# A change to a kernel

A Trainium2 kernel in raw Bass. Each change is traced through the code before it is run; then its result is given, and at the end why.

## The inputs

From the reference program:

~~~python
D_MODEL = 1024
BATCH = 1
SEQ = 512
DEPTH = 2
HEAD_DIM = 64
A_Q_HEADS = 8
A_KV_HEADS = 2
WINDOW = 128
ROPE_DIM = HEAD_DIM // 4
ROPE_THETA = 500000.0
B_HEADS = 4
B_DK = 64
B_DV = 64
C_HEADS = 4
C_DK = 64
C_DV = 64
CONV_WIDTH = 4
CHUNK = 64
D_FF = -(-8 * D_MODEL // (3 * 256)) * 256
D_MIX = A_Q_HEADS * HEAD_DIM + B_HEADS * B_DV + C_HEADS * C_DV
C_CONV_CH = C_HEADS * (2 * C_DK + C_DV)
IN_SIZES = (A_Q_HEADS * HEAD_DIM, A_KV_HEADS * HEAD_DIM, A_KV_HEADS * HEAD_DIM,
            B_HEADS * B_DK, B_HEADS * B_DK, B_HEADS * B_DV, B_HEADS * B_DV,
            C_CONV_CH, C_HEADS * C_DV, C_HEADS, C_HEADS)
D_IN = sum(IN_SIZES)
NORM_EPS = 1e-6
GRID_W = 64
CTX_LEN = 256
A_HEADS = 8
A_HEAD_DIM = 64
ROPE_THETA_2 = 10000.0
Q_BLOCK = 128
B_HEAD_DIM = 128
B_CHUNK = 128
B_CONV = 3
POOL_WINDOWS = (2, 4, 8, 16)
POOL_GROUP = D_MODEL // 4
N_EXPERTS = 16
EC_FACTOR = 2
D_EXPERT = 1024
A_Q = A_HEADS * A_HEAD_DIM
A_KV = A_KV_HEADS * A_HEAD_DIM
def setup_inputs(seed=0):
    out = dict(first_inputs(seed))
    for name, value in second_inputs(seed + 1).items():
        if name != "x":
            out[name + "_2"] = value
    return out
def setup_inputs(seed=0):
    import zlib
    import numpy as np
    out = dict(_drawn_inputs(seed))
    spreads = {}
    factors = {'attn_q_norm': 8.0,
     'attn_k_norm': 8.0,
     'attn_sinks': 8.0,
     'hgrn_out_norm': 5.556,
     'gdn_out_norm': 7.043,
     'ctx_2': 3.091,
     'g_norm1_2': 8.0,
     'g_norm2_2': 6.673,
     'g_qnorm_2': 8.0,
     'g_knorm_2': 8.0,
     'g_hnorm_2': 8.0,
     'g_final_2': 2.965}
    for name, (base, spread) in spreads.items():
        noise = np.random.default_rng([zlib.crc32(name.encode()), seed]).standard_normal(out[name].shape)
        drawn = base * np.exp(spread * noise) if base else spread * noise
        out[name] = __import__('jax').numpy.asarray(drawn.astype(out[name].dtype))
    for name, factor in factors.items():
        out[name] = (out[name] * factor).astype(out[name].dtype)
    return out
~~~

## The kernel

This version passes the check below. Parts that the changes do not touch are left out, as marked.

~~~python
from contextlib import ExitStack
import numpy as np
import concourse.bass as bass
from concourse import mybir
ALU = mybir.AluOpType
ACT = mybir.ActivationFunctionType
F32 = mybir.dt.float32
I32 = mybir.dt.int32
F32R = mybir.dt.float32r
AX = mybir.AxisListType
P = 128
D = 1024
KB = D // P
T = 512
NT = T // P
TC = 256
# ... lines 17 to 19 left out
E = 16
# ... lines 21 to 24 left out
H1 = 4
LEVELS = (64, 32, 16, 8, 4, 2, 1)
# ... lines 27 to 41 left out
def constants():
# ... lines 43 to 69 left out
    half = 8
# ... lines 71 to 74 left out
    first = {}
# ... lines 76 to 79 left out
    delta = row + P - kj
# ... lines 81 to 97 left out
def packed(tables):
    at, n = {}, 0
    for name, a in tables.items():
        at[name] = (n, n + a.shape[1])
# ... lines 102 to 141 left out
        self.weights, self.layer, self.v, self.cond, self.to = weights, layer, v, cond, to
        self.bias = f"ada_b{layer}" if weights == "ada_w" else f"b_mod{layer}"
PLANS = {
# ... lines 145 to 237 left out
def build(nc, args, out, par):
    a = args
    general, first_t, even_t, pool_t = (packed(t)[1] for t in constants())
    with ExitStack() as ctx:
        sizes = {"ring": RING * PANEL, "consts": general["freq"][1], "stage_tables": pool_t["count16"][1],
                 "params": par["final"][1], "x": KB * T, "h": KB * T, "mix": KB * T, "proj": 23 * T, "work": 15 * T,
# ... lines 244 to 250 left out
        x, h, mix = (plain[n].rearrange("p (k t) -> p k t", k=KB) for n in ("x", "h", "mix"))
        proj_all, work, small = (plain[n] for n in ("proj", "work", "small"))
        proj = proj_all[:, :].rearrange("p (k t) -> p k t", k=23)
        ps = ctx.enter_context(nc.psum_tensor("ps", [P, 8, 512], F32))
# ... lines 255 to 261 left out
        def param(name, k=None):
            lo, hi = par[name]
            return params[:, lo:hi] if k is None else params[:, lo + k:lo + k + 1]
        def cut(buffer, start, size, **shape):
            v = buffer[:, start:start + size]
            if not shape:
                return v
            names_ = " ".join(shape)
            return v.rearrange(f"p ({names_}) -> p {names_}", **shape)
        cond = cut(small, 0, 8 * 8, v=8, k=8)
# ... lines 272 to 279 stand in the diff
        def two(buffer, at):
            return cut(buffer, at, 2 * T, b=2, t=T)
        def four(buffer, at):
            return cut(buffer, at, 4 * T, h=4, t=T)
        hbuf = h.rearrange("p k t -> p (k t)")
        sq, rstd = two(work, 1024), two(work, 2048)
        cos_t, sin_t = work[:, 0:T], work[:, T:2 * T]
        rope_a, rope_b = two(work, 3072), two(work, 4096)
        gn_sq, gn_rstd = sq, rstd
        krep = work[:, 5120:5120 + 2 * 640].rearrange("p (g t) -> p g t", g=2)
        prob = hbuf[:, 0:2048].rearrange("p (i n k) -> p i n k", i=2, n=4)
        probT = cut(hbuf, 2048, 1024, j=8, q=P)
        vtok, w_tok = cut(hbuf, 3072, 512, n=4, f=P), cut(work, 0, 2048, n=4, f=T)
        positions = work[:, 7168:7680].bitcast(I32)
        trig_a, trig_k = work[:, 4096:4608], work[:, 4608:5120]
        conv_dst = two(work, 3072)
        in_sq, in_rstd, rope_tmp = two(work, 3072), proj[:, 10:12, :], work[:, 7168:7680]
        log_f = two(work, 4096)
        b_cum, b_e, b_d = (two(hbuf, 1024 * i) for i in range(3))
        b_q, b_k = (two(hbuf, 3072), two(work, 5632)), (two(work, 0), two(work, 6656))
        b_at = four(work, 1024)
        b_vt, b_kdt = cut(work, 3072, 1024, c=4, f=256), cut(work, 4096, 1024, c=4, f=256)
        b_s, b_tmp = cut(work, 5120, 256, b=2, e=P), cut(work, 5376, 256, b=2, e=P)
        g_A, g_T, g_Y = (four(work, 2048 * i) for i in range(3))
        g_X = four(proj_all, 2048)
        g_vt, g_kdt = cut(proj_all, 4096, 1024, c=4, f=256), cut(proj_all, 5120, 1024, c=4, f=256)
# ... lines 306 to 309 left out
        g_s = cut(work, 7168, 256, b=2, e=P)
# ... lines 311 to 317 stand in the diff
        e_sq, e_rstd, c_sq = two(proj_all, 14 * T), two(proj_all, 16 * T), cut(proj_all, 10 * T, 2048, k=KB, t=TC)
        c_rstd = cut(proj_all, 18 * T, T, b=2, t=TC)
        e_dst, c_dst = two(proj_all, 16 * T), cut(proj_all, 2 * T, T, b=2, t=TC)
        e_in_sq, e_in_rstd = e_dst, two(proj_all, 14 * T)
        def ctx_proj(i):
            if 2 <= i < 8:
                return work[:, 6144 + (i - 2) * TC:6144 + (i - 1) * TC]
            if i in (1, 10):
                return {1: proj_all[:, 22 * T:22 * T + TC], 10: proj_all[:, 5 * T:5 * T + TC]}[i]
            at = even_t["mask_b"][1] + {0: 0, 8: 1, 9: 2}[i] * TC
            return stage_tables[:, at:at + TC]
        e_krep, e_vtok = cut(hbuf, 0, 1536, g=2, t=768), cut(hbuf, 1536, 768, j=6, f=P)
        e_prob, e_probT = cut(work, 0, 1536, i=2, k=768), cut(work, 1536, 1536, i=2, j=6, q=P)
        e_tok = cut(work, 3072, 2048, n=4, f=T)
        m_kt, m_vt = cut(hbuf, 0, 3072, j=6, f=T), cut(work, 0, 3072, j=6, f=T)
        m_wT, m_z = cut(hbuf, 3072, 1024, i=8, t=P), cut(work, 3072, 1024, i=8, e=P)
        m_h = cut(work, 4096, 2048, j=4, f=T)
        m_wt_raw, m_kw, m_tmp = (cut(proj_all, 1024 * i, 1024, i=8, t=P) for i in range(3))
        m_raw = stats[:, 336:432]
        m_ig, m_lf, m_b, m_a, m_tot = (cut(stats, 96 + 48 * i, 48, d=2, n=24) for i in range(5))
        (m_n, m_prev, m_M, m_end, m_neg, m_wi, m_floor, m_ws, m_dec, m_rs, m_rm, m_am, m_u, m_v) = (
            stats[:, 336 + 8 * i:344 + 8 * i] for i in range(14))
        r_aff, r_gt, r_eq, r_sel, r_slot, r_tmp = (cut(stats, 64 * i, 64, n=4, e=E) for i in range(6))
        r_top, r_need, r_max, r_thr = stats[:, 384:392], stats[:, 392:408], stats[:, 408:412], stats[:, 412:428]
        r_affT, r_thr_rows = two(work, 6144), work[:, 7168:7296]
        h_tok, sel = cut(mixflat, 0, 4096, n=4, f=D), cut(work, 0, 4096, n=4, c=D)
        r_pg, x_sel, e_act = work[:, 6144:7168], cut(work, 4096, 1024, k=KB, c=P), work[:, 5120:6144]
        r_pgT, y_store = cut(hbuf, 0, 4096, i=8, t=T), cut(proj_all, 0, 8192, i=8, d=D)
        e_actT, e_tmp = cut(proj_all, 8192, 1024, k=KB, c=P), proj_all[:, 9216:10240]
# ... lines 347 to 406 left out
        def ff_high(k):
            if 4 <= k < 20:
                return (mix if k < 12 else h)[:, (k - 4) % 8, :]
            at = {0: 4096, 1: 4608, 2: 0, 3: 512, 20: 3072, 21: 3584}[k]
            return work[:, at:at + T]
        def even_block(s):
            n, at, width = even_blocks[s]
# ... lines 414 to 421 left out
        def make_link(eng, name):
            count = [0]
            def link(ins):
                count[0] += 1
                ins.then_inc(sem[name], 1)
# ... lines 427 to 438 left out
        def _(pe):
            due = Due(sem)
            at, free, splits = [0], [0], [0]
            def mm(o, lhsT, rhs, start, stop, signal=None, **kw):
                i = pe.matmul(o, lhsT, rhs, start=start, stop=stop, **kw)
                if signal:
                    i.then_inc(sem[signal], 1)
                elif free[0]:
                    i.then_inc(sem["panel_used"], free[0])
                    free[0] = 0
# ... lines 449 to 452 left out
            def turn(o, i, signal=None, n=P):
                t = pe.transpose(o, i, ident[0:n, 0:n])
                if signal:
                    t.then_inc(sem[signal], 1)
# ... lines 457 to 466 left out
            def modulation(name):
                plan = PLANS[name]
                pe.wait_ge(*due("cond"))
# ... lines 470 to 484 left out
            def mod_columns(i):
                pe.wait_ge(*due("mod_sb"))
                if i >= 2:
                    pe.wait_ge(*due("mod_ready"))
# ... lines 489 to 496 left out
            def late_vector(plan, i):
                if i >= 2:
                    pe.wait_ge(*due("mod_ready"))
# ... lines 500 to 509 left out
            def late_turn(i):
                pe.wait_ge(*due("mod_sb"))
# ... lines 512 to 533 left out
            def project_in():
# ... lines 535 to 543 left out
                for i, b in enumerate(PROJ_ORDER):
                    width = P if b < 22 else 8
                    at_ = next(blocks for blocks in PROJ_PANELS if b in blocks).index(b)
                    if at_ == 0:
                        if i:
                            free[0] += 1
# ... lines 550 to 553 left out
                    for k in range(KB):
                        if i == 0:
                            pe.wait_ge(*due("lo"))
                        mm3(ps[0:width, i % 4, :], (w[0][:, k, s], w[1][:, k, s]), (mix[:, k, :], h[:, k, :]),
# ... lines 558 to 564 left out
                free[0] += 1
# ... lines 566 to 568 left out
            def head_norm(n):
                for b in range(n):
# ... lines 571 to 595 stand in the diff
                    turn(ps[:, 7, n * P:n * P + P], proj[:, 5, n * P:n * P + P], "vt" if n == NT - 1 else None)
                pe.wait_ge(*due("krep_sb", 2))
# ... lines 598 to 607 left out
                def turns(hd):
                    pe.wait_ge(*due("pexp"))
                    for n in range(NT):
                        for j in range(2):
                            turn(ps[:, 4 + n // 2, (n % 2 * 2 + j) * P:(n % 2 * 2 + j) * P + P],
# ... lines 613 to 624 left out
                for hd in range(8):
                    if hd < 6:
# ... lines 627 to 642 stand in the diff
                for b in range(4):
                    for n in range(NT):
                        turn(ps[:, b, n * P:n * P + P], v[:, n, b * P:b * P + P], "att" if n == NT - 1 else None)
            def chunk_turns(src, n, banks, signal):
                for b in range(n):
# ... lines 648 to 671 stand in the diff
                    pe.wait_ge(*due("b_state"))
                    cs = slice(c * P, c * P + P)
                    for b in range(2):
                        for s in range(2):
                            r = slice(s * 64, s * 64 + 64)
                            mm(ps[r, b, cs], b_s[:, b, r], b_e[:, b, cs], True, False)
                            mm(ps[r, b, cs], b_vt[:, c, b * P + s * 64:b * P + s * 64 + 64], b_at[:, 2 * b + s, cs],
                               False, True)
                    if c < NT - 1:
                        for b in range(2):
# ... lines 682 to 691 stand in the diff
                for hd in range(H1):
# ... lines 693 to 698 stand in the diff
                    for c in range(NT):
                        mm(ps[:, hd, c * P:c * P + P], g_beta[:, hd * 4 + c:hd * 4 + c + 1].to_broadcast([P, P]),
# ... lines 701 to 703 left out
                for n in range(2):
                    if n == 0:
                        pe.wait_ge(*due("g_kb"))
                    for hd in range(H1):
# ... lines 708 to 710 left out
                            pe.wait_ge(*due("g_acc"))
                        for c in range(NT):
# ... lines 713 to 722 stand in the diff
                    for half in range(2):
                        pe.wait_ge(*due("g_al"))
                        for hd in (2 * half, 2 * half + 1):
# ... lines 726 to 729 left out
                    for half in range(2):
                        for hd in (2 * half, 2 * half + 1):
                            pe.wait_ge(*due("g_x_sb"))
                        for hd in (2 * half, 2 * half + 1):
                            if half:
                                pe.wait_ge(*due("g_yt"))
                            for c in range(NT):
                                cs = slice(c * P, c * P + P)
# ... lines 738 to 743 stand in the diff
                                for c in range(NT):
                                    cs = slice(c * P, c * P + P)
# ... lines 746 to 750 left out
                for c in range(NT):
# ... lines 752 to 756 left out
                    for hd in range(H1):
                        mm(ps[:, 1, hd * 64:hd * 64 + 64], g_Y[:, hd, cs], g_rhs[:, hd * 64:hd * 64 + 64],
                           True, True, "g_vn" if hd == H1 - 1 else None)
# ... lines 760 to 764 left out
                            mm(ps[r, 2 + b, cs], g_vnew[:, b * P + s * 64:b * P + s * 64 + 64], g_qk[:, 2 * b + s, cs],
                               False, True)
# ... lines 767 to 772 stand in the diff
                        pe.wait_ge(*due("ff", 2))
                    for s in range(2):
                        w = halved_panel()
                        for j in range(2):
                            for k in range(KB):
                                if jj == s == j == 0:
                                    pe.wait_ge(*due("lo"))
                                mm3(ps[:, jj % 2 * 4 + 2 * s + j, :], (w[0][:, k, j * P:j * P + P], w[1][:, k, j * P:j * P + P]),
                                    (mix[:, k, :], h[:, k, :]), k == 0, k == KB - 1, "gu" if k == KB - 1 else None)
                        free[0] += 1
                pe.wait_ge(*due("ff", 2))
                for half in range(2):
                    if half:
                        pe.wait_ge(*due("ff", 2))
                    for k0 in range(0, FB, 4):
                        w = halved_panel()
                        for k in range(k0, min(k0 + 4, FB)):
                            if half == 0:
                                pe.wait_ge(*due("lo"))
                            for m in range(4):
                                s = slice(m * P, m * P + P)
                                mm3(ps[:, 4 - 4 * half + m, :], (w[0][:, k - k0, s], w[1][:, k - k0, s]),
                                    (ff_high(k), proj[:, k, :]), k == 0, k == FB - 1, "down" if k == FB - 1 else None,
                                    "half_used" if m == 3 and k in (k0 + 3, FB - 1) else None)
                        free[0] += 1
# ... lines 798 to 800 left out
            def project_even():
                plan = PLANS["even"]
# ... lines 803 to 812 left out
                for i, b in enumerate(EVEN_ORDER):
# ... lines 814 to 842 left out
                    if i == 13:
                        pe.wait_ge(*due("mod_ready", 2))
# ... lines 845 to 862 left out
            def attention():
# ... lines 864 to 877 left out
                def turns(i):
                    if i >= 2:
                        pe.wait_ge(*due("mixed"))
                    bank = 4 + i % 2 * 2
# ... lines 882 to 957 left out
            def experts(l):
# ... lines 959 to 964 left out
                plan = PLANS["moe"] if l == 0 else ()
# ... lines 966 to 1036 left out
                if plan:
                    pe.wait_ge(*due("mod_ready", 2))
                gather(0)
                for p in range(8):
# ... lines 1041 to 1054 left out
                    for k in range(KB):
                        turn(ps[:, k // 4, k % 4 * P:k % 4 * P + P], e_act[:, k * P:k * P + P], "aT" if k == KB - 1 else None)
# ... lines 1057 to 1063 left out
            def pooling():
# ... lines 1065 to 1071 left out
                free[0] += 1
            def layer(l):
                norm()
                due("h", KB)
                project_in()
# ... lines 1077 to 1087 stand in the diff
                project_halved(8, (h, mix), signal="y", used="y_used")
# ... lines 1089 to 1096 left out
            for l in range(2):
                layer(l)
            def moe_layer(l):
                barrier()
                norm()
                if l == 0:
                    pe.wait_ge(*due("cond"))
                    for i in range(2):
                        late_vector(PLANS["moe"], i)
# ... lines 1106 to 1110 left out
            def even_layer():
                norm(e_sq)
                norm(c_sq, 5)
                pe.wait_ge(*due("cond"))
                for i in range(2):
                    late_vector(PLANS["even"], i)
# ... lines 1117 to 1137 left out
        def _(act):
# ... lines 1139 to 1144 left out
            def to(signal, ins):
                ins.then_inc(sem[signal], 1)
# ... lines 1147 to 1168 left out
            def late_row(i):
                act.wait_ge(*due("mod_row"))
                if i >= 2:
                    act.wait_ge(*due("mod_tr"))
# ... lines 1173 to 1177 left out
            def mod_row(i):
                act.wait_ge(*due("mod_row"))
                if i >= 2:
                    act.wait_ge(*due("mod_tr"))
                to("mod_sb", f(mod_rows[:, i % 2, :], ps[:, i % 2, 0:256], ACT.Copy))
            def norm(x_, h_, scale, shift, hi=None):
# ... lines 1184 to 1193 left out
                for k in range(KB):
                    act.wait_ge(*due("xn"))
                    to("h", f(h_[:, k, :], h_[:, k, :], ACT.Identity, scale=scale[:, k:k + 1],
                              bias=0.0 if shift is None else shift[:, k:k + 1]))
# ... lines 1198 to 1258 left out
            def head_norm(src, mean):
# ... lines 1260 to 1263 left out
                for b in range(n):
# ... lines 1265 to 1270 left out
                    link(f(r, ps[:, 4 + b % 2, 0:t], ACT.Ln, scale=1.0 / 64 if mean else 1.0, bias=EPS))
                    to("gn_rstd", f(r, r, ACT.Exp, scale=-0.5))
                due("gn", min(n, 2))
            def windows(l):
# ... lines 1275 to 1279 left out
                def exponentials(hd):
                    act.wait_ge(*due("smax"))
                    pr, o = prob[:, hd % 2, :, :], 24 * (hd % 2)
                    for n in range(NT):
                        f(pr[:, n, :], pr[:, n, :], ACT.Exp, bias=stats[:, o + 4 + n:o + 5 + n],
                          accum_out=stats[:, o + 8 + n:o + 9 + n])
                    to("pexp", f(stats[:, o + 12:o + 16], stats[:, o + 4:o + 8], ACT.Exp, bias=param(f"sinks{l}", hd)))
                conditions(f"layer{l}")
                exponentials(0)
# ... lines 1289 to 1300 stand in the diff
                    f(mix[:, b, :], ps[:, b, :], ACT.Copy)
            def hgrn():
                act.wait_ge(*due("b_v"))
                to("b_v_sb", f(b_vt, ps[:, 4:6, :].rearrange("p b (c f) -> p (b c) f", c=2), ACT.Copy))
                for n in range(len(LEVELS)):
# ... lines 1306 to 1316 stand in the diff
                f(mix[:, 4:6, :], ps[:, 0:2, :], ACT.Copy)
            def delta(l):
                act.wait_ge(*due("g_gates"))
                link(f(g_sp[:, 0:32], ps[:, 7, 0:32], ACT.Copy))
                sp = g_sp[:, 0:32].rearrange("p (c g h) -> p c g h", c=4, g=2)
                beta = g_beta.rearrange("p (h c) -> p c h", c=4)
                link(f(beta, sp[:, :, 0, :], ACT.Exp, scale=-1.0))
                to("g_gates_sb", f(stats[:, 40:44], param(f"a_log{l}"), ACT.Exp))
                act.wait_ge(*due("g_v"))
                to("g_v_raw", f(g_vt, ps[:, 4:6, :].rearrange("p b (c f) -> p (b c) f", c=2), ACT.Copy))
                act.wait_ge(*due("g_sum"))
                link(f(g_kdf, g_g, ACT.Abs))
                link(f(g_kdf, g_kdf, ACT.Exp, scale=-1.0))
                to("g_ln", f(g_kdf, g_kdf, ACT.Ln, bias=1.0))
                act.wait_ge(*due("g_cum"))
                link(f(g_gt, ps[:, 7, 64:80], ACT.Copy))
                link(f(g_tot, ps[:, 7, 96:112], ACT.Copy))
                for s in range(2):
                    r = slice(64 * s, 64 * s + 64)
                    i = f(g_last[r, 0:8].rearrange("p (b c) -> p b c", b=2),
# ... lines 1337 to 1342 stand in the diff
                    to("g_eg", f(g_eg[r, hd // 2, :], ps[r, hd, :], ACT.Exp))
                act.wait_ge(*due("g_diff"))
                to("g_decay", f(g_L, g_L, ACT.Exp))
                act.wait_ge(*due("g_kdiff"))
# ... lines 1347 to 1352 stand in the diff
                for _ in LEVELS[:-1]:
                    for hd in range(H1):
                        act.wait_ge(*due("g_x"))
                        to("g_x_sb", f(g_X[:, hd, :], ps[:, hd, :], ACT.Copy))
# ... lines 1357 to 1362 stand in the diff
                act.preload_act_table_set("silu_and_others")
# ... lines 1364 to 1386 left out
            def norms_even():
                def root(sums, r, tmp):
                    link(f(tmp, sums, ACT.Ln, scale=1.0 / D, bias=EPS))
                    to("rstd", f(r, tmp, ACT.Exp, scale=-0.5))
                def blocks(h_, hi, scale, shift, k):
                    act.wait_ge(*due("xn"))
                    link(f(h_[:, k, :], h_[:, k, :], ACT.Identity, scale=scale[:, k:k + 1], bias=shift[:, k:k + 1]))
# ... lines 1394 to 1474 left out
            def attention():
                for i in range(4):
                    act.wait_ge(*due("krep"))
                    g, c = i // 2, i % 2
                    dst = e_krep[:, g, 0:TC] if c else e_krep[:, g, TC:TC + T]
# ... lines 1480 to 1488 left out
                def tokens_out(i):
# ... lines 1490 to 1492 left out
                    at = 256 + hd // 4 * 64
# ... lines 1494 to 1496 left out
                for i in range(8 * NT):
# ... lines 1498 to 1500 left out
                    bank = 4 + i % 2 * 2
# ... lines 1502 to 1534 left out
            def experts(l):
# ... lines 1536 to 1542 left out
                for i in range(8):
                    n, half = i // 2, i % 2
# ... lines 1545 to 1571 left out
            def layer(l):
# ... lines 1573 to 1596 left out
            act.dma_start(stage_tables[:, 0:first_t["band0"][1]], a["first"]).then_inc(sem["const_in"], 16)
# ... lines 1598 to 1644 left out
        def _(dve):
# ... lines 1646 to 1648 left out
            def to(signal, ins):
                ins.then_inc(sem[signal], 1)
# ... lines 1651 to 1656 left out
            def conditions(name):
# ... lines 1658 to 1661 left out
                at = 0
# ... lines 1663 to 1669 left out
            def mod_column(plan, n, late=False):
                vec = plan[n]
                dve.wait_ge(*due("mod_tr"))
                at = (6 + n % 2, 256) if late else (2 + n % 2, 0)
                turned = ps[:, at[0], at[1]:at[1] + 256].rearrange("p (j r) -> p j r", j=2)
# ... lines 1675 to 1679 left out
                if n == len(plan) - 1:
                    dve.wait_ge(*due("mod_ready", len(plan)))
# ... lines 1682 to 1721 left out
            def windows(l):
                to("krep_pad", dve.memset(krep[:, :, 0:P], 0.0))
                def maxima(hd):
# ... lines 1725 to 1731 left out
                    to("smax", ts(stats[:, o + 4:o + 8], stats[:, o:o + 4], param(f"sinks{l}", hd), -1.0, ALU.max, ALU.mult))
                def normalise(hd):
                    o = 24 * (hd % 2)
# ... lines 1735 to 1750 stand in the diff
                    if hd < 7:
                        if hd >= 1:
                            dve.wait_ge(*due("probT"))
# ... lines 1754 to 1767 stand in the diff
                    coefficient(0, param("norm_mix1"), 1)
                else:
                    coefficient(0, param("norm10"), 1)
                    coefficient(2, param("norm10"), 1, 1)
            def gated_out(at, gain, gate):
                for b in range(2):
                    m = mix[:, at + b, :]
# ... lines 1775 to 1778 left out
            def lower_bounds():
                lb, rest = stats[:, 232:234], stats[:, 236:238]
                link(tt(lb, param("lb0"), param("lb1"), ALU.subtract))
# ... lines 1782 to 1785 left out
            def hgrn(l):
# ... lines 1787 to 1792 left out
                    return v.rearrange("p b (j t) -> p (b j) t", t=n)
                def difference(s):
# ... lines 1795 to 1804 stand in the diff
                        else:
                            m = table(first_t, name).bitcast(I32).unsqueeze(1).to_broadcast([P, 4, P])
                            to("b_acc", dve.copy_predicated(o, m, s))
                    dve.wait_ge(*due("b_acc", H1))
                difference(LEVELS[0])
                for n in range(1, len(LEVELS) + 1):
# ... lines 1811 to 1813 left out
                    dve.wait_ge(*due("b_qk", 2 if n == 1 else 1))
# ... lines 1815 to 1820 stand in the diff
                dve.wait_ge(*due("b_decay"))
# ... lines 1822 to 1824 left out
                for c in range(NT - 1):
# ... lines 1826 to 1828 left out
                    for b in range(2):
# ... lines 1830 to 1835 stand in the diff
                def convolve(b):
                    src, dst = proj[:, 14 + b, :], conv_dst[:, b % 2, :]
                    w = [param(f"conv{l}", j * 6 + b) for j in range(4)]
                    link(ts(dst, src, w[3], None, ALU.mult))
                    for back in range(1, 4):
                        i = stt(out=dst[:, back:T], in0=src[:, 0:T - back], scalar=w[3 - back], in1=dst[:, back:T],
# ... lines 1842 to 1858 left out
                link(ts(stats[:, 240:241], param(f"q_norm{l}"), 0.125, None, ALU.mult))
# ... lines 1860 to 1891 left out
            def delta(l):
# ... lines 1893 to 1898 left out
                to("g_sum", tt(hc(g_g), sp[:, :, 1, :].rearrange("p c h -> p h c"),
                               param(f"dt{l}").unsqueeze(2).to_broadcast([P, 4, 4]), ALU.add))
# ... lines 1901 to 1910 left out
                for hd in range(H1):
# ... lines 1912 to 1915 left out
                                     hc(g_gt)[:, hd, :].unsqueeze(2).to_broadcast([P, 4, P]), ALU.subtract))
# ... lines 1917 to 1922 stand in the diff
                    i = tt(g_kb[r, hd // 2, :], proj[r, 16 + hd // 2, :], ps[r, hd, :], ALU.mult)
# ... lines 1924 to 1926 left out
                for dst in (g_A, g_qk):
                    for hd in range(H1):
                        dve.wait_ge(*due("g_score"))
                        to("g_acc", tt(dst[:, hd, :], ps[:, hd, :], g_L[:, hd, :], ALU.mult))
                dve.wait_ge(*due("g_acc", 2 * H1))
                levels = tuple(reversed(LEVELS[:-1]))
                def level_blocks(n):
                    m = table(first_t, f"level{levels[n]}").unsqueeze(1).to_broadcast([P, 8, P])
                    for half in range(2):
                        v = slice(2 * half, 2 * half + 2)
# ... lines 1937 to 1947 left out
                for c in range(NT):
                    v = g_kdt[:, c, :].rearrange("p (h e) -> p h e", h=4)
# ... lines 1950 to 1955 stand in the diff
                    if n + 1 < len(levels):
                        level_blocks(n + 1)
                    for hd in range(H1):
                        dve.wait_ge(*due("g_dy"))
                        if s != LEVELS[0]:
# ... lines 1961 to 1963 left out
                due("g_x", H1)
                dve.wait_ge(*due("g_yt", H1 * len(LEVELS[:-1])))
                to("g_state", dve.memset(g_s, 0.0))
# ... lines 1967 to 1972 stand in the diff
                        link(tt(g_stmp, ps[:, 4, 0:256].rearrange("p (b e) -> p b e", b=2),
                                halves.unsqueeze(1).to_broadcast([P, 2, P]), ALU.mult))
                        for b in range(2):
                            i = stt(out=g_s[:, b, :], in0=g_s[:, b, :], scalar=g_last[:, 4 * b + c:4 * b + c + 1],
# ... lines 1977 to 1982 stand in the diff
            def project_out(gate):
                lower_panels()
                for k in range(KB):
                    lower(h[:, k, :], mix[:, k, :])
# ... lines 1987 to 1991 left out
            def add(gate, m, bank, signal, done):
                dve.wait_ge(*due(signal))
                to(done, stt(out=x[:, m, :], in0=ps[:, bank, :], scalar=gate[:, m:m + 1], in1=x[:, m, :],
# ... lines 1995 to 2055 left out
            def project_even():
                plan = PLANS["even"]
# ... lines 2058 to 2104 left out
            def mlstm():
                dve.wait_ge(*due("m_raw"))
                raw = m_raw.rearrange("p (j d g h) -> p j d g h", j=6, d=2, g=2)
                bias = param("b_gate").rearrange("p (d g h) -> p d g h", d=2, g=2)
# ... lines 2109 to 2200 left out
            def experts(gate, l):
                plan = PLANS["moe"]
# ... lines 2203 to 2219 left out
                for i in range(CAP // 8):
                    src, dst = r_affT[0:E, i % 2, :], r_affT[0:E, (i + 1) % 2, :]
# ... lines 2222 to 2289 left out
            def layer(l):
# ... lines 2291 to 2380 left out
~~~

## The check

Each version is built for the chip and then run in the instruction-level simulator with its race detector on. The run must end, and the outputs must be finite and agree with the reference within bounds. A version can fail by a data race, a semaphore race, a deadlock, NaN or inf, wrong values, a read of memory that it has not written, or a refusal by the build. The simulator fills memory that was never written with NaN and refuses most reads of bytes that still belong to an earlier tile. The race detector takes semaphore waits and drains, with what follows from them, as order. Queue order serves between TensorE's matmuls and transposes, except in the row-tile case below; on another engine it does not order a compute instruction's write after an earlier compute instruction's read, whatever the distance. It also counts as data races, when nothing orders them, two engines on one PSUM bank and 32-partition quadrant, reads included; two matmuls from different row tiles of one tiling mode into one bank and quadrant; and two Pool instructions in which different Q7 cores both read or both write the same 16 partitions, the cores being counted from each operand's start partition. A wait on an engine's compute instruction covers its earlier compute instructions. Most reads of SBUF or PSUM bytes last written under another tensor's name are refused, padding included.

## Change 1, to the kernel above

~~~diff
--- before.py
+++ after.py
@@ -272,8 +272,9 @@
         mod = cut(small, 64, 96, w=2, v=6, k=8)
         coef = cut(small, 160, 32, w=4, k=8)
         stats = small[:, 192:640]
-        creps = [cut(work, at, KB * 32, k=KB, r=32) for at in (2560, 2816)]
-        mod_rows = cut(work, 2048, 512, b=2, n=256)
+        mixflat = mix.rearrange("p k t -> p (k t)")
+        creps = [cut(mixflat, at, KB * 32, k=KB, r=32) for at in (3072, 3328)]
+        mod_rows = cut(mixflat, 3584, 512, b=2, n=256)
         creps_late, mod_rows_late = cut(proj_all, 10240, KB * 32, k=KB, r=32), cut(proj_all, 10496, 512, b=2, n=256)
         hflat = h.rearrange("p k t -> p (k t)")
         ones, ident, halves = const("ones"), const("ident"), const("halves")
@@ -311,7 +312,6 @@
         g_rhs, g_vnew, g_stmp = work[:, 7424:7680], work[:, 6144:6400], cut(work, 6400, 256, b=2, e=P)
         g_g, g_beta, g_gt, g_tot, g_kdf, g_last = (stats[:, 64 + 16 * i:80 + 16 * i] for i in range(6))
         g_sp = stats[:, 160:224]
-        mixflat = mix.rearrange("p k t -> p (k t)")
         x_ctx = cut(proj_all, 0, 2048, k=KB, t=TC)
         hc_lo, hc_hi = cut(work, 0, 2048, k=KB, t=TC), cut(work, 2048, 2048, k=KB, t=TC)
         block_hi = [cut(work, at, 1024, k=KB, n=P) for at in (4096, 5120)]
@@ -571,25 +571,23 @@
                     pe.wait_ge(*due("gn_sq"))
                     mm(ps[:, 4 + b % 2, :], halves, gn_sq[:, b % 2, :], True, True, "gn_sum")
                 due("gn", n)
-            def mod_vector(i, vec):
-                if i:
+            def mod_panels(l, i, first, bank):
+                vec = PLANS[f"layer{l}"][i]
+                if first == 0 and 0 < i < 5:
                     pe.wait_ge(*due("mod_ready"))
-                for j in range(4):
+                for j in (first, first + 1):
                     w = panel()
                     for k in (2 * j, 2 * j + 1):
                         for g in range(4):
-                            if k % 2 and g == 3 and j < 3:
-                                free[0] += 1
-                            mm(ps[32 * g:32 * g + 32, 7, 0:256], creps[vec.cond][:, k, :],
+                            mm(ps[32 * g:32 * g + 32, bank, 0:256], creps[vec.cond][:, k, :],
                                w[:, k % 2, g * 256:g * 256 + 256],
                                k == 0, k == KB - 1, "mod_row" if k == KB - 1 and g == 3 else None)
-                free[0] += 1
-            def mod_turn(i):
+                    free[0] += 1
+            def mod_turn(i, bank):
                 pe.wait_ge(*due("mod_sb"))
                 for j in range(2):
-                    turn(ps[:, 7, 256 + j * P:384 + j * P], mod_rows[:, i % 2, j * P:j * P + P], "mod_tr" if j else None)
+                    turn(ps[:, bank, 256 + j * P:384 + j * P], mod_rows[:, i % 2, j * P:j * P + P], "mod_tr" if j else None)
             def windows(l):
-                plan = PLANS[f"layer{l}"]
                 for g in range(2):
                     mm(ps[:, g, :], const(f"dup{g}"), proj[:, 4, :], True, True, "krep")
                 for n in range(NT):
@@ -627,16 +625,9 @@
                         scores(hd + 2)
                     if hd:
                         output(hd - 1)
-                    if 1 <= hd <= 6:
-                        mod_turn(hd - 1)
                     turns(hd)
-                    if hd == 0:
-                        pe.wait_ge(*due("cond"))
-                    if hd < 6:
-                        mod_vector(hd, plan[hd])
                 output(7)
                 due("smax", 2)
-                due("mod_ready")
                 pe.wait_ge(*due("w_mixed"))
                 to_features(w_tok)
             def to_features(v):
@@ -648,24 +639,31 @@
                     for c in range(NT):
                         turn(ps[:, banks + c // 2, (c % 2 * 2 + b) * P:(c % 2 * 2 + b) * P + P],
                              src[:, b, c * P:c * P + P], signal if b == n - 1 and c == NT - 1 else None)
-            def hgrn():
+            def hgrn(l):
                 chunk_turns(proj[:, 10:12, :], 2, 4, "b_v")
                 for n in range(len(LEVELS) + 1):
                     pe.wait_ge(*due("b_qk"))
                     if n == 1:
                         pe.wait_ge(*due("b_v_sb"))
+                    if n == 0:
+                        pe.wait_ge(*due("cond"))
                     for hd in range(H1):
                         r = slice(hd % 2 * 64, hd % 2 * 64 + 64)
                         q = proj[r, 6 + hd // 2, :] if n == 0 else b_q[n % 2][r, hd // 2, :]
                         k = proj[r, 8 + hd // 2, :] if n == 0 else b_k[n % 2][r, hd // 2, :]
-                        if n >= 2:
+                        if n * H1 + hd >= 7:
                             pe.wait_ge(*due("b_acc"))
                         for c in range(NT):
-                            mm(ps[:, n % 2 * 4 + hd, c * P:c * P + P], k[:, c * P:c * P + P], q[:, c * P:c * P + P],
+                            mm(ps[:, (n * H1 + hd) % 7, c * P:c * P + P], k[:, c * P:c * P + P], q[:, c * P:c * P + P],
                                True, True, "b_score" if c == NT - 1 else None)
-                pe.wait_ge(*due("b_acc", 2 * H1))
+                    if n % 3 < 2:
+                        mod_panels(l, n // 3, n % 3 * 2, 7)
+                    else:
+                        mod_turn(n // 3, 7)
+                pe.wait_ge(*due("b_acc", 7))
                 pe.wait_ge(*due("b_kd"))
                 chunk_turns(b_d, 2, 4, "b_kdT")
+                mod_turn(2, 7)
                 pe.wait_ge(*due("b_kdT_sb"))
                 pe.wait_ge(*due("b_acc", 0))
                 for c in range(NT):
@@ -682,10 +680,12 @@
                             mm(ps[:, 4, b * P:b * P + P], b_kdt[:, c, b * P:b * P + P], b_vt[:, c, b * P:b * P + P],
                                True, True, "b_ds" if b else None)
                 mm(ps[:, 5, 0:P], ident, ident, True, True, "b_out")
-            def delta():
+            def delta(l):
                 for c in range(NT):
                     turn(ps[:, 7, c * 8:c * 8 + 8], proj[0:8, 22, c * P:c * P + P], "g_gates" if c == NT - 1 else None, 8)
                 chunk_turns(proj[:, 18:20, :], 2, 4, "g_v")
+                for first in (0, 2):
+                    mod_panels(l, 3, first, 6)
                 pe.wait_ge(*due("g_g"))
                 mm(ps[:, 7, 64:80], const("upto"), g_g, True, True)
                 mm(ps[:, 7, 96:112], ones, g_g, True, True, "g_cum")
@@ -693,6 +693,7 @@
                     for c in range(NT):
                         mm(ps[:, hd, c * P:c * P + P], g_g[:, hd * 4 + c:hd * 4 + c + 1].to_broadcast([P, P]),
                            const("upto"), True, True, "g_rows" if c == NT - 1 else None)
+                mod_turn(3, 6)
                 pe.wait_ge(*due("g_eg", H1))
                 pe.wait_ge(*due("g_diffs", H1))
                 for hd in range(H1):
@@ -713,10 +714,13 @@
                             mm(ps[:, hd, c * P:c * P + P], proj[r, 16 + hd // 2, c * P:c * P + P],
                                rhs[:, c * P:c * P + P], True, True, "g_score" if c == NT - 1 else None)
                 pe.wait_ge(*due("g_acc", H1))
+                for first in (0, 2):
+                    mod_panels(l, 4, first, 6)
                 pe.wait_ge(*due("g_y"))
                 for hd in range(H1):
                     for c in range(NT):
                         turn(ps[:, hd, c * P:c * P + P], g_Y[:, hd, c * P:c * P + P], "g_t" if c == NT - 1 else None)
+                mod_turn(4, 6)
                 pe.wait_ge(*due("g_t_sb", H1))
                 for n, s in enumerate(reversed(LEVELS[:-1])):
                     last = s == LEVELS[0]
@@ -738,6 +742,8 @@
                                 mm(ps[:, 4 + hd % 2, cs], g_X[:, hd, cs], g_Y[:, hd, cs], True, True,
                                    "g_dy" if c == NT - 1 else None)
                         if not last:
+                            if n == half == 0:
+                                pe.wait_ge(*due("mod_ready"))
                             for hd in (2 * half, 2 * half + 1):
                                 if half:
                                     pe.wait_ge(*due("g_tt"))
@@ -767,6 +773,11 @@
                     for b in range(2):
                         mm(ps[:, 4, b * P:b * P + P], g_kdt[:, c, b * P:b * P + P], g_vnew[:, b * P:b * P + P],
                            True, True, "g_ds" if b else None)
+                    if c < 2:
+                        mod_panels(l, 5, 2 * c, 6)
+                    if c == 2:
+                        mod_turn(5, 6)
+                due("mod_ready")
             def swiglu():
                 for jj in range(FB // 2):
                     if jj >= 2:
@@ -1077,11 +1088,11 @@
                 barrier()
                 windows(l)
                 barrier()
-                hgrn()
+                hgrn(l)
                 barrier()
                 head_norm(2)
                 barrier()
-                delta()
+                delta(l)
                 barrier()
                 head_norm(2)
                 barrier()
@@ -1289,12 +1300,12 @@
                 for hd in range(8):
                     if hd < 7:
                         exponentials(hd + 1)
-                    if 1 <= hd <= 6:
-                        act.wait_ge(*due("mod_row"))
-                        to("mod_sb", f(mod_rows[:, (hd - 1) % 2, :], ps[:, 7, 0:256], ACT.Copy))
                     act.wait_ge(*due("probT"))
                     to("probT_sb", f(probT, ps[:, 4:6, :].rearrange("p b (j q) -> p (b j) q", j=4), ACT.Copy))
                 features_out()
+            def row_out(i, bank):
+                act.wait_ge(*due("mod_row"))
+                to("mod_sb", f(mod_rows[:, i % 2, :], ps[:, bank, 0:256], ACT.Copy))
             def features_out():
                 for b in range(4):
                     act.wait_ge(*due("att"))
@@ -1306,11 +1317,14 @@
                     act.wait_ge(*due("b_diff"))
                     link(f(b_d, b_d, ACT.Abs))
                     to("b_decay", f(b_e, b_d, ACT.Exp, scale=-1.0))
+                    if n in (2, 5):
+                        row_out(n // 3, 7)
                 act.wait_ge(*due("b_qd"))
                 link(f(b_e, b_cum, ACT.Exp))
                 to("b_decay", f(b_d, b_d, ACT.Exp, scale=-1.0))
                 link(f(stats[:, 32:40].rearrange("p (b c) -> p b c", b=2),
                        b_cum.rearrange("p b (c t) -> p b c t", c=4)[:, :, :, P - 1], ACT.Exp))
+                row_out(2, 7)
                 act.wait_ge(*due("b_kdT"))
                 to("b_kdT_sb", f(b_kdt, ps[:, 4:6, :].rearrange("p b (c f) -> p (b c) f", c=2), ACT.Copy))
                 act.wait_ge(*due("b_out"))
@@ -1337,6 +1351,7 @@
                           ps[r, 7, 96:112].rearrange("p (b s c) -> p b s c", b=2, s=2)[:, :, s, :], ACT.Exp)
                     link(i)
                 to("g_cols", f(stats[:, 44:48], stats[:, 40:44], ACT.Copy))
+                row_out(3, 6)
                 for hd in range(H1):
                     r = slice(hd % 2 * 64, hd % 2 * 64 + 64)
                     act.wait_ge(*due("g_rows"))
@@ -1347,6 +1362,7 @@
                 to("g_kdf", f(g_kdf, g_kdf, ACT.Exp))
                 act.wait_ge(*due("g_k"))
                 to("g_k_sb", f(g_kdt, ps[:, 4:6, :].rearrange("p b (c f) -> p (b c) f", c=2), ACT.Copy))
+                row_out(4, 6)
                 for hd in range(H1):
                     act.wait_ge(*due("g_t"))
                     to("g_t_sb", f(g_T[:, hd, :], ps[:, hd, :], ACT.Copy))
@@ -1357,6 +1373,9 @@
                 for c in range(NT):
                     act.wait_ge(*due("g_vn"))
                     to("g_vn_sb", f(g_vnew, ps[:, 1, 0:256], ACT.Copy))
+                    if c == 2:
+                        row_out(5, 6)
+                due("mod_tr", 6)
                 act.wait_ge(*due("g_ds", NT))
                 f(mix[:, 6:8, :], ps[:, 2:4, :], ACT.Copy)
             def swiglu():
@@ -1735,16 +1754,6 @@
                     dve.wait_ge(*due("w_att"))
                     to("w_mixed", tt(w_tok[:, :, hd * 64:hd * 64 + 64], ps[:, 6, hd % 2 * 256:hd % 2 * 256 + 256].rearrange("p (n e) -> p n e", n=4),
                                      stats[:, o + 16:o + 20].unsqueeze(2).to_broadcast([P, 4, 64]), ALU.mult))
-                def columns_out(i):
-                    vec = plan[i]
-                    dve.wait_ge(*due("mod_tr"))
-                    turned = ps[:, 7, 256:512].rearrange("p (j r) -> p j r", j=2)
-                    for w, dst in enumerate(vec.to):
-                        for g in range(4):
-                            ins = tt(mod[:, dst, vec.v, 2 * g:2 * g + 2], turned[:, :, 32 * g + 16 * w],
-                                     param(vec.bias)[:, vec.v * KB + 2 * g:vec.v * KB + 2 * g + 2], ALU.add)
-                    to("mod_ready", ins)
-                plan = PLANS[f"layer{l}"]
                 conditions(f"layer{l}")
                 maxima(0)
                 for hd in range(8):
@@ -1754,14 +1763,21 @@
                         maxima(hd + 1)
                     if hd:
                         normalise(hd - 1)
-                    if 1 <= hd <= 6:
-                        columns_out(hd - 1)
                     o = 24 * (hd % 2)
                     dve.wait_ge(*due("pexp"))
                     link(tt(stats[:, o + 16:o + 20], stats[:, o + 8:o + 12], stats[:, o + 12:o + 16], ALU.add))
                     link(dve.reciprocal(stats[:, o + 16:o + 20], stats[:, o + 16:o + 20]))
                 normalise(7)
                 due("probT", 2)
+            def columns_out(l, i, bank):
+                vec = PLANS[f"layer{l}"][i]
+                dve.wait_ge(*due("mod_tr"))
+                turned = ps[:, bank, 256:512].rearrange("p (j g r) -> p g j r", j=2, g=4)
+                for w, dst in enumerate(vec.to):
+                    ins = tt(mod[:, dst, vec.v, :].rearrange("p (g j) -> p g j", j=2), turned[:, :, :, 16 * w],
+                             param(vec.bias)[:, vec.v * KB:vec.v * KB + KB].rearrange("p (g j) -> p g j", j=2), ALU.add)
+                to("mod_ready", ins)
+            def coefficients(l):
                 dve.wait_ge(*due("mod_ready", 6))
                 coefficient(1, param(f"norm_ffn{l}"), 4)
                 if l == 0:
@@ -1795,10 +1811,10 @@
                     c = blocks_of(b_cum, 2 * s)
                     to("b_diff", tt(blocks_of(b_d, 2 * s), c, c[:, :, s - 1:s].to_broadcast([P, T // s, 2 * s]), ALU.subtract))
                 def gather(n):
-                    name, bank = f"level{LEVELS[n - 1]}" if n else None, n % 2 * 4
+                    name = f"level{LEVELS[n - 1]}" if n else None
                     for hd in range(H1):
                         dve.wait_ge(*due("b_score"))
-                        s = ps[:, bank + hd, :].rearrange("p (c t) -> p c t", c=4)
+                        s = ps[:, (n * H1 + hd) % 7, :].rearrange("p (c t) -> p c t", c=4)
                         o = b_at[:, hd, :].rearrange("p (c t) -> p c t", c=4)
                         if name is None:
                             to("b_acc", tt(o, s, ident.unsqueeze(1).to_broadcast([P, 4, P]), ALU.mult))
@@ -1815,6 +1831,8 @@
                     if n < len(LEVELS):
                         difference(LEVELS[n])
                     gather(n - 1)
+                    if n in (3, 6):
+                        columns_out(l, n // 3 - 1, 7)
                 gather(len(LEVELS))
                 c = blocks_of(b_cum, P)
                 to("b_qd", tt(blocks_of(b_d, P), c, c[:, :, P - 1:P].to_broadcast([P, 8, P]), ALU.subtract))
@@ -1830,6 +1848,8 @@
                         i = stt(out=b_s[:, b, :], in0=b_s[:, b, :], scalar=stats[:, 32 + 4 * b + c:33 + 4 * b + c],
                                 in1=b_tmp[:, b, :], op0=ALU.mult, op1=ALU.add)
                     to("b_state", i)
+                    if c == 0:
+                        columns_out(l, 2, 7)
                     due("b_state")
                 due("b_state")
             def project_in(l):
@@ -1917,6 +1937,7 @@
                 dve.wait_ge(*due("g_diffs", H1))
                 to("g_diff", ts(g_L, g_L, 0.0, None, ALU.min))
                 to("g_kdiff", tt(g_kdf, g_tot, g_gt, ALU.subtract))
+                columns_out(l, 3, 6)
                 for hd in range(H1):
                     r = slice(hd % 2 * 64, hd % 2 * 64 + 64)
                     dve.wait_ge(*due("g_brows"))
@@ -1950,6 +1971,7 @@
                     i = tt(v, v, hc(g_kdf)[:, :, c:c + 1].to_broadcast([P, 4, 64]), ALU.mult)
                 link(i)
                 dve.wait_ge(*due("g_t_sb", H1))
+                columns_out(l, 4, 6)
                 for n, s in enumerate(levels):
                     if n:
                         dve.wait_ge(*due("g_x", H1))
@@ -1967,6 +1989,8 @@
                 for c in range(NT):
                     dve.wait_ge(*due("g_r"))
                     to("g_rhs", tt(g_rhs, g_vt[:, c, :], ps[:, 0, 0:256], ALU.subtract))
+                    if c == 3:
+                        columns_out(l, 5, 6)
                     dve.wait_ge(*due("g_ds"))
                     if c < NT - 1:
                         dve.wait_ge(*due("g_state"))
@@ -1977,6 +2001,7 @@
                                     in1=g_stmp[:, b, :], op0=ALU.mult, op1=ALU.add)
                         to("g_state", i)
                 due("g_state")
+                coefficients(l)
             def residual(gate, signal, done, blocks=range(KB)):
                 for m in blocks:
                     add(gate, m, m % 4 if signal == "y" else m, signal, done)
~~~

### Trace

1. Inventory, in diff order.
- Buffers: `creps` and `mod_rows` move from `work[2048:3072]` to `mixflat[3072:4096]`, which is mix blocks 6 and 7. `mixflat` is defined earlier.
- PE: `mod_vector` becomes `mod_panels(l, i, first, bank)`, two panels per call. `mod_turn` takes a bank. `windows` loses all modulation.
- PE `hgrn(l)`: the score bank becomes `(n * H1 + hd) % 7`, and bank 7 carries vectors 0 to 2.
- PE `delta(l)`: bank 6 carries vectors 3 to 5, with a new `mod_ready` wait in the level loop.
- ACT: `row_out(i, bank)` is called in hgrn and delta, and `due("mod_tr", 6)` is new.
- DVE: `columns_out(l, i, bank)` gets a merged access pattern, `gather` gets the rotating bank, and `coefficients(l)` moves to the end of delta.

2. Does anything overwrite mix blocks 6 and 7 while they hold `creps` and `mod_rows`? `conditions` still runs in windows, after `project_in` has read all of `mix[:, k, :]`, with barriers between. Windows writes `mix[:, b, :]` for b below 4, hgrn writes `mix[:, 4:6, :]`, and delta's `f(mix[:, 6:8, :], ps[:, 2:4, :], ACT.Copy)` comes last. That write waits for the fourth `g_ds`. The last `creps` read is at c=1 and the last `mod_rows` read is `mod_turn(5, 6)` at c=2, both ahead of the c=3 `g_ds` on PE, so the wait covers them. ACT's own write of `mod_rows` is ordered through `mod_sb`, PE and `g_ds`. The gated output on blocks 4 and 5 is apart. Lines 306 to 309 and the early modulation's placement are left out; no printed line conflicts.

3. Score banks in hgrn. There are 8 rounds of 4, so indices 0 to 31. Waits start at index 7: 25 single `b_acc` waits, then `due("b_acc", 7)`, for 32 in total, which matches 32 increments. Index 7 is n=1, hd=3, bank 0, and waits for index 0's `b_acc`. Index 31 uses bank 3 and waits for index 24's, also bank 3. DVE reads `(n * H1 + hd) % 7`, the same bank. Banks 4 and 5 first hold the `b_v` transposes; index 4 comes at n=1, after `b_v_sb`.

4. Rotation by 7 flips hd parity: index 0 uses rows 0-63 and index 7 uses rows 64-127, both in bank 0. Is that a row-tile collision? The Trainium skill (PSUM page) says two TensorE writes from different row tiles of one tiling mode into one bank and quadrant collide when in flight together, so queue order is not enough. Here index 7 waits `b_acc` 1, which DVE raises after waiting `b_score` 1, attached to the last matmul of index 0. That is order by semaphore for every pair seven apart. The tail's `chunk_turns(b_d, 2, 4, ...)` comes after all 32. Closed.

5. Deadlock in hgrn? DVE round n makes b_qk(n), issues the next difference, then runs gather(n-1). PE round n needs at most index 4n-4, the first of gather(n-1), which needs only round n-1 scores.
- First vector: panels at n=0 and 1, turn at n=2. ACT's `row_out(0, 7)` follows its `b_decay` for n=2 and needs PE n=1 only. DVE's `columns_out(l, 0, 7)` at n=3 follows gather(2) and needs PE's n=2 turn.
- PE n=3 calls `mod_panels(l, 1, 0, 7)` and waits `mod_ready` 1, raised by DVE n=3, which does not need anything after PE's n=3 scores.
- Vector 1 repeats this at 3, 4, 5 and DVE 6. Vector 2 has panels at n=6 and 7. Its turn comes after `b_kdT`, ACT's `row_out(2, 7)` comes after `b_decay` is signalled and before its `b_kdT` wait, and its columns come at c=0 after `b_state`.
No cycle.

6. Bank 7 in hgrn: PE writes, ACT reads after `mod_row`, PE turns after `mod_sb`, DVE reads after `mod_tr`, and PE writes again after `mod_ready`. Scores stay in 0 to 6 and outputs in 0, 1, 4 and 5. The accumulation pauses between two panels, but no other `start` touches bank 7, so the partial sum and its bits survive.

7. Delta. Vector 3's panels precede `g_cum` on PE, and ACT reaches `row_out(3, 6)` after `g_cols`, needing nothing later from PE. PE's turn follows the `g_rows` matmuls. DVE's `columns_out(l, 3, 6)` comes before it waits `g_brows`, and its `mod_tr` precedes PE's `g_brows` work. Vector 4's panels wait `mod_ready` 4; ACT handles the row before its `g_t` loop, and DVE takes the columns after `g_t_sb`, before level 0. Bank 6 may then be used by the left-out level matmuls; `if n == half == 0: pe.wait_ge(*due("mod_ready"))` orders that against the DVE read.

8. Vector 5: panels at c=0 and 1, ACT row after `g_vn_sb` at c=2, turn after PE's c=2 `g_ds`, DVE columns at c=3 after `g_rhs`. PE c=2 does not need DVE's c=3. Recurrence banks are 0 to 4. PE `mod_ready` use: i=1, 2, 3, 4, the level wait, and the final `due`, six per layer, equal to six increments.

9. Panels. Order is still i=0..5, j=0..3, with no other printed panel user between. `free[0] += 1` now follows a panel's last matmul, so the release rides the next unsignalled matmul. Within a call that is the next panel's first matmul; otherwise a later unsignalled matmul carries it, such as scores with c below 3 or delta's recurrence. One panel stays held a little longer, which closes with a ring of at least two slots.

10. `mod_rows[:, i % 2, :]`: `row_out(i)` waits mod_row(i), issued by PE after turn i-2, so the slot has been read.

11. `columns_out` values: the new source index is j*128 + 32g + 16w, going to mod column 2g+j with bias 2g+j. The old form read `turned[:, j, 32g+16w]` into the same column. One PSUM input and one SBUF input on DVE are legal.

12. ACT's `due("mod_tr", 6)` only advances a counter. Two layers give 12, and PE makes 12 `mod_tr` increments, so later waits such as `late_row` for i≥2 name reachable values. If a left-out line already counted them, a later wait would be too high; no printed line does.

13. Removed waits in windows. DVE's rewrite of `stats[o+16:o+20]` was near a `mod_tr` wait. It is still after the `w_att` wait of hd-1, and old round 7 also ran without a modulation wait. ACT's rewrite of `probT` at hd waits on turns(hd), which PE issues after output(hd-1). `coefficients(l)` now ends delta; its visible users, the output gate and later norms, come after the barrier.

14. Weighing: no fault is found. The riskiest new access is the row-tile flip in a reused score bank, closed by `if n * H1 + hd >= 7: pe.wait_ge(*due("b_acc"))`. The remaining doubt is left-out users of mix blocks 6 and 7 and the `mod_tr` counter. The forecast is a pass.

Verdict before the run: it passes the check (chance of passing: 77 in 100).

### Result

The version passed the check.

## Why change 1 passed

A near version deadlocked:

~~~text
DeadlockException: Deadlock detected!
simulate(): machine quiescent with 11 timeline(s) still parked — deadlock:
  Core 0: PE waits for DVE, DVE waits for PE.
  Core 0: PE is stuck at I-3100 (EventSemaphore, just before kernel.py:443): mod_ready (Sem115) is 7 and must be >= 8. DVE I-18144 (TensorTensor, kernel.py:1777) would add 1, but comes 11 instructions after I-18126, where DVE is stuck; 16 more instructions would add to it.
  Core 0: DVE is stuck at I-18126 (TensorTensor, kernel.py:1991): g_r (Sem201) is 9 and must be >= 10. PE I-3120 (Matmult, kernel.py:443) would add 1, but comes 18 instructions after I-3100, where PE is stuck; 18 more instructions would add to it.
[cut]
~~~

From that version to this one:

~~~diff
--- before.py
+++ after.py
@@ -574,5 +574,5 @@
             def mod_panels(l, i, first, bank):
                 vec = PLANS[f"layer{l}"][i]
-                if i and first == 0:
+                if first == 0 and 0 < i < 5:
                     pe.wait_ge(*due("mod_ready"))
                 for j in (first, first + 1):
~~~

The easiest place to break was the `mod_ready` count on PE. Each layer increments it six times, and PE now consumes six: `mod_panels` for vectors 1 to 4, the new wait at `if n == half == 0:` in the level loop, and the final `due("mod_ready")`. The level-loop wait already covers vector 4's `columns_out`, so vector 5 needs no further wait, and `if first == 0 and 0 < i < 5:` leaves it out.

The near version's `if i and first == 0:` made vector 5 take a sixth wait before its first panel, at c=0 of delta's recurrence. The sixth increment is vector 5's own, from `columns_out(l, 5, 6)` at c=3. The message shows this: `mod_ready` is 7 and must be 8, while DVE I-18144 would add 1. DVE stands at I-18126, the `g_rhs` op waiting on `g_r`, which PE I-3120 would raise after I-3100. The 7 is likely five vectors of this layer on top of two earlier increments in left-out lines. The deciding rule comes from the code and the message: a wait cannot name an increment that its own later work feeds.

On a chip. No chip run of this version is shown, and a pass in the simulator leaves that open.

The trace in hindsight. The forecast was right. Step 8 decided it: it counted "i=1, 2, 3, 4, the level wait, and the final `due`, six per layer", which leaves vector 5 out, and it checked that PE at c=2 does not need DVE at c=3. It did not quote the condition `0 < i < 5` that excludes vector 5. Steps 2 and 12 rested partly on left-out lines, and step 9 on an unseen ring size. In the simulator the pass settles the doubts about mix blocks 6 and 7, the `mod_tr` counter and the held panel. The row-tile order in step 4 rests on `b_acc` waits in the code.

To carry over. When a wait is moved or a new one is added for the same semaphore, recount the waits per layer against the increments, and check that each wait names work which does not depend on the instructions behind it.
